# A change to a kernel

A Trainium2 kernel in raw Bass. Each change is traced through the code before it is run; then its result is given, and at the end why.

## The inputs

From the reference program:

~~~python
D_MODEL = 1024
BATCH = 1
SEQ = 256
DEPTH = 2
DEC_BATCH = 8
DEC_SEQ = 1
PAST_LEN = 2048
PAGE_SIZE = 128
S5_WIDTH = D_MODEL // 2
S5_GROUP = 16
S5_GROUPS = S5_WIDTH // S5_GROUP
S5_STATE = 64
GDN_HEAD_DIM = 128
GDN_WIDTH = D_MODEL // 2
GDN_HEADS = GDN_WIDTH // GDN_HEAD_DIM
GDN_CONV = 4
GDN_CHUNK = 64
QKV_WIDTH = 3 * GDN_WIDTH
D_FF = (7 * D_MODEL) // 2
N_EXPERTS = 8
TOP_K = 2
N_DENSE = (DEPTH + 1) // 2
N_MOE = DEPTH // 2
N_MOD = 6
NORM_EPS = 1e-6
L2_EPS = 1e-6
IN_SIZES = (S5_WIDTH, QKV_WIDTH, GDN_WIDTH, GDN_HEADS, GDN_HEADS, D_MODEL, D_MODEL)
IN_COLS = S5_WIDTH + QKV_WIDTH + GDN_WIDTH + 2 * GDN_HEADS + 2 * D_MODEL
kernel_name = 'hybrid_s5_gdn_adaln_moe_step'
~~~

The reference program's inputs, by name, type and shape:

~~~text
x_prompt: float32 [1, 256, 1024]
x_sample: float32 [8, 1, 1024]
c_prompt: float32 [1, 1024]
c_sample: float32 [8, 1024]
state_s5_re: float32 [2, 8, 32, 64]
state_s5_im: float32 [2, 8, 32, 64]
state_gdn: float32 [2, 8, 4, 128, 128]
state_conv: float32 [2, 8, 3, 1536]
g_mix: float32 [2, 1024]
g_ffn: float32 [2, 1024]
g_final: float32 [1024]
w_ada: float32 [2, 1024, 6144]
b_ada: float32 [2, 6144]
w_in: float32 [2, 1024, 4616]
s5_lambda_re: float32 [2, 32, 64]
s5_lambda_im: float32 [2, 32, 64]
s5_log_dt: float32 [2, 32]
s5_b_re: float32 [2, 32, 64, 16]
s5_b_im: float32 [2, 32, 64, 16]
s5_c_re: float32 [2, 32, 16, 64]
s5_c_im: float32 [2, 32, 16, 64]
s5_d: float32 [2, 512]
w_s5_glu: float32 [2, 512, 2048]
gdn_conv_w: float32 [2, 4, 1536]
gdn_a_log: float32 [2, 4]
gdn_dt_bias: float32 [2, 4]
gdn_norm_w: float32 [2, 128]
w_gdn_out: float32 [2, 512, 1024]
w_out: float32 [2, 1024, 1024]
w_ffn_gate_up: float32 [1, 1024, 7168]
w_ffn_down: float32 [1, 3584, 1024]
w_router: float32 [1, 1024, 8]
b_router: float32 [1, 8]
w_exp_gate_up: float32 [1, 8, 1024, 7168]
w_exp_down: float32 [1, 8, 3584, 1024]
~~~

## The kernel

This version passes the check below. Parts that the changes do not touch are left out, as marked.

~~~python
import math
from contextlib import ExitStack
import numpy as np
import concourse.bass as bass
from concourse import mybir
ALU = mybir.AluOpType
ACT = mybir.ActivationFunctionType
AX = mybir.AxisListType
F32 = mybir.dt.float32
F32R = mybir.dt.float32r
I32 = mybir.dt.int32
P = 128
D = 1024
SEQ = 256
NB = 8
N = SEQ + NB
KD = D // P
DEPTH = 2
S5W = D // 2
G5, C5, ST = 32, 16, 64
UT = S5W // P
JT = G5 * ST // P
HD = 128
NH = 4
QT = 3 * NH
TAPS = 4
HALF = SEQ // 2
NC = SEQ // HALF
# ... lines 29 to 35 stand in the diff
RING = 7
SPL = 4
ADA_T = 6 * D // P
ADA_S = KD * 2
# ... lines 40 to 51 left out
OUT_S, OUT_POOL = KD * NH // SLOT + KD, 5
UP_S, DOWN_S = 2 * FT * KD // SLOT, FT * KD // SLOT
FFN_S = UP_S + DOWN_S
MIX0_END = ADA_S * (2 + len(ADA_IN[0])) + MIX_S
# ... lines 56 to 62 stand in the diff
               ("lam_re", JT), ("lam_im", JT), ("log_dt", JT), ("a_log", NH), ("dt_bias", NH), ("g_final", KD),
               ("b_router", NE), ("quad", 4)):
    COLS[_n] = (_at, _w)
    _at += _w
NCOL = _at
MASKS = ["ident", "upper", "strict", "blk", "blkT", "lev0", "lev1", "lev2"]
BASE = 16
def trunk_program(nc, x_in, c_in, cols_in, masks_in, iota_in, sel_in, bpk_in, cpk_in, bt_in, s5s_in, gdn_in, conv_in,
                  wab_in, wr_in, w_in, y_out, s5_out, gdnp_out, gdns_out, conv_out):
    with ExitStack() as ctx:
        def sb(name, shape, dt=F32):
            return ctx.enter_context(nc.sbuf_tensor(name, shape, dt))
        sems = {}
        def sem(name):
            if name not in sems:
                sems[name] = ctx.enter_context(nc.semaphore(name))
            return sems[name]
        xT = sb("xT", [P, KD, N])
        hT = sb("hT", [P, KD, N])
        slab = sb("slab", [P, QT * (3 + N) + QT * N])
# ... lines 83 to 85 left out
        ring = sb("ring", [P, RING, SLOT * P])
# ... lines 87 to 90 left out
        cols = sb("cols", [P, DEPTH, NCOL])
        masks = sb("masks", [P, len(MASKS), P])
        selw = sb("selw", [P, NE, NE])
# ... lines 94 to 96 left out
        whi = sb("whi", [P, SPL, SLOT * P], F32R)
        wlo = sb("wlo", [P, SPL, SLOT * P], F32R)
        s5s = sb("s5s", [P, DEPTH, JT, 2, NB])
        conv0 = sb("conv0", [P, DEPTH, QT, NB, 3])
        wab = sb("wab", [P, DEPTH, KD, 2 * NH])
        wr = sb("wr", [P, KD, NE])
# ... lines 103 to 124 left out
        ywt = sb("ywt", [P, 1])
        bank = [ctx.enter_context(nc.psum_tensor(f"bank{b}", [P, 512], F32)) for b in range(8)]
        where = lambda t: nc.lookup_mls(t).memorylocations[0].addr
        arena_at, slab_at = where(arena), where(slab)
        def over(name, shape, base, at, dt=F32R):
            return nc.alloc_sbuf_tensor_at(name, shape, dt, offset=base + 4 * at)
# ... lines 131 to 133 left out
        ident, upper, strict, blk, blkT = (masks[:, i, :] for i in range(5))
        def ar(at, *shape):
            n = int(np.prod(shape))
            v = arena[:, at:at + n]
            if len(shape) == 2:
                return v.rearrange("p (a b) -> p a b", b=shape[1])
            if len(shape) == 3:
                return v.rearrange("p (a b c) -> p a b c", b=shape[1], c=shape[2])
            return v
        B1 = 1024
# ... lines 144 to 161 left out
        s0 = ar(5 * B1, NH * NB, P)
# ... lines 163 to 176 left out
        mg, lg = over("mg", [P, KD, N], slab_at, NH * (3 + N) + 4), over("lg", [P, KD, N], where(hT), 0)
        upairs = ((where(bpk), 0, where(ckk), 0), (where(cpk), 0, where(bt), 0), (arena_at, 12 * B1, arena_at, 13 * B1))
        usplit = [(over(f"uhi{i}", [P, SLOT * P], a, b), over(f"ulo{i}", [P, SLOT * P], c, e))
                  for i, (a, b, c, e) in enumerate(upairs)]
# ... lines 181 to 191 stand in the diff
        dsel = over("dsel", [P, 3, PAIR], arena_at, at_e + 4 * CH + D + N)
        dw = ar(at_e + 4 * CH + D + N + 3 * PAIR, 3, CAP)
        iota = ar(at_e + 4 * CH + D + N + 3 * PAIR + 3 * CAP, PASSES * CAP)
# ... lines 195 to 218 left out
        def taken(eng, name):
# ... lines 220 to 225 stand in the diff
        stream = Stream()
        def weights(pe):
            r = stream.pos % RING
            if stream.blk == 0:
                pe.wait_ge(landed[r], 16 * (stream.pos // RING + 1))
# ... lines 231 to 235 left out
        def mm(pe, out, rhs, start, stop):
            first = stream.blk == 0
# ... lines 238 to 249 left out
        def takes(eng, ins, name):
# ... lines 251 to 273 stand in the diff
                body(e, e, e // 2, e, e % 2, None)
            body.finish(NE)
            eng.wait_ge(sem("cnt_done"), 1)
            most = eng.value_load(cnt[0:1, 0:1])
            with eng.If(most > CAP):
                with eng.Fori(1, PASSES) as a:
                    body.begin(a * (NE + 1), a * (NP + 1), a)
                    with eng.Fori(0, NP) as i:
                        for s in range(2):
                            body(a * NE + i * 2 + s, a * (NE + 1) + i * 2 + s, a * (NP + 1) + i, i * 2 + s, s, a)
# ... lines 284 to 293 stand in the diff
            for step, n in UNITS.items():
# ... lines 295 to 312 left out
        def _(pe):
# ... lines 314 to 321 left out
                        ins.then_inc(sem("spl_used"), SPL - 1)
# ... lines 323 to 747 left out
                        ins.then_inc(sem("spl_used"), 1)
                return ins
            def dense():
                drained()
                BODY = 4 * RING
                with pe.Fori(0, UP_S // BODY) as it:
                    for s in range(BODY):
                        f, half = s // 2, s % 2
                        pe.wait_ge(sem("lo_done"), it * BODY + (s + 1))
                        if half == 0:
                            pe.wait_ge(sem("act_done"), it * (BODY // 2) + f if f >= 2 else it * (BODY // 2 - 1 + f) + 1)
# ... lines 759 to 764 left out
                        if half:
                            ins.then_inc(sem("up_full"), 1)
                for m in range(KD):
                    if m >= 2:
                        pe.wait_ge(sem("down_taken"), m - 1)
                    for k in range(FT):
                        b = m * FT + k
                        s, i = UP_S + b // SLOT, b % SLOT
                        if i == 0:
                            pe.wait_ge(sem("lo_done"), s + 1)
                        if m == 0 and k % 2 == 0:
                            pe.wait_ge(sem("al_done"), k + 2)
                        ins = split_product(bank[4 + m % 2][:, 0:N], lambda t: t[:, s % SPL, i * P:(i + 1) * P],
                                            ahi[:, k, :], alo[:, k, :], k == 0, k == FT - 1, i == 0)
                    ins.then_inc(sem("down_full"), 1)
# ... lines 780 to 786 stand in the diff
                    pe.wait_ge(sem("h_act"), 2 * KD + k + 1)
# ... lines 788 to 810 left out
                        ins = pe.matmul(o, upper[0:m, 0:m], rt[0:m, g, :], start=g == 0, stop=True)
# ... lines 812 to 829 stand in the diff
                    pe.wait_ge(sem("down_taken"), g * KD + (KD + m - 1))
                    pe.matmul(bank[4 + m % 2][:, 0:N], yh[:, m * P:(m + 1) * P], dcT[:, :], start=True, stop=False)
                    pe.matmul(bank[4 + m % 2][:, 0:N], yl[:, m * P:(m + 1) * P], dcT[:, :],
# ... lines 833 to 843 stand in the diff
                                pe.wait_ge(sem("ye_done"), g * 2 + m // 4 + 1)
# ... lines 845 to 853 left out
                                ins.then_inc(sem("down_full"), 1)
                        if t == 0:
                            ins.then_inc(sem("smp_full"), 1)
# ... lines 857 to 896 stand in the diff
                        pe.wait_ge(sem("dw_done"), g * 3 + 3)
                        pe.wait_ge(sem("down_taken"), g * KD + 2 * KD - 1)
                        for t in range(3):
# ... lines 900 to 923 stand in the diff
            mixer(1)
# ... lines 925 to 932 left out
        def _(sp):
            def segment(n0, n1, before, gone, each):
                def load(n, at=None):
                    sp.dma_start(ring[:, n % RING, :], w_in[n if at is None else at]).then_inc(landed[n % RING], 16)
# ... lines 937 to 944 left out
                for n in range(n0 + RING * (whole + 1), n1):
                    sp.wait_ge(sem(gone), each + n - n0 - RING + 1)
                    load(n)
            def mixer_slot(l, n0, n1):
                def wait(n):
                    if n == n1 - 1:
                        filled(sp, ("wo", l, KD - 1))
                    else:
                        sp.wait_ge(used, (MIX0_END - 1) * l + n - n0 + 1)
                return wait
            first = ADA_S + RING
            for n in range(first):
                if n >= RING:
                    sp.wait_ge(used, n - RING + 1)
                sp.dma_start(ring[:, n % RING, :], w_in[n]).then_inc(landed[n % RING], 16)
            sp.dma_start(cpk[:, :, :, :], cpk_in[0]).then_inc(sem("c5_in"), 16)
# ... lines 961 to 970 stand in the diff
            m1 = mixer_slot(1, FFN0_END, MIX1_END)
            for n in range(MIX1_END, MIX1_END + RING):
                m1(n - RING)
# ... lines 974 to 982 stand in the diff
            sp.wait_ge(sem("cnt_done"), 1)
            most = sp.value_load(cnt[0:1, 0:1])
            with sp.If(most > CAP):
# ... lines 986 to 988 left out
            for k in range(0, KD, 2):
                sp.wait_ge(sem("y_done"), k + 2)
                sp.dma_start(y_out[:, k:k + 2, :], hT[:, k:k + 2, :]).then_inc(sem("y_out"), 16)
            sp.wait_ge(sem("y_out"), 16 * KD // 2)
        @block.scalar
        def _(act):
            act.dma_start(cT[:, :, :], c_in).then_inc(ld["c"], 16)
            act.dma_start(cols[:, :, :], cols_in).then_inc(ld["cols"], 16)
            act.dma_start(xT[:, :, :], x_in).then_inc(ld["x"], 16)
# ... lines 998 to 1043 left out
            def mixer(l):
# ... lines 1045 to 1054 left out
                for m in range(UT + S5_STEPS):
# ... lines 1056 to 1066 left out
                    if UT <= m < UT + QT:
                        taken(act, name)
                        act.activation(cv[:, m - UT, 0:SEQ], raw[:, m - UT, 0:SEQ], ACT.Copy,
                                       scale=col(l, "conv_w", m - UT, 1)).then_inc(sem("tap_done"), 1)
                    if m == UT:
                        act.wait_ge(sem("tab_half"), l + 1)
                        act.activation(sinT[:, :, 1, 0:HALF // 2], sinT[:, :, 0, 0:HALF // 2], ACT.Copy,
                                       scale=-1.0).then_inc(sem("tab_done"), 1)
# ... lines 1075 to 1202 left out
            def high(r, land, m, count):
                act.wait_ge(landed[r], land)
                act.wait_ge(sem("spl_used"), count)
                act.activation(whi[:, m % SPL, :], ring[:, r, :], ACT.Copy).then_inc(sem("hi_done"), 1)
# ... lines 1207 to 1224 left out
            def dense_tile(it, f):
                act.wait_ge(sem("up_full"), it * (BODY // 2) + (f + 1))
                act.wait_ge(sem("act_done"), it * (BODY // 2) + (f + 1))
                act.activation(sg[:, f % 2, :], bank[2 * (f % 2)][:, 0:N], ACT.Silu).then_inc(sem("silu_done"), 1)
                act.wait_ge(sem("act_done"), it * (BODY // 2) + (f + 2))
                act.activation(ahi[:, bass.ds(it * (BODY // 2) + f, 1), :], sg[:, f % 2:f % 2 + 1, :],
                               ACT.Copy).then_inc(sem("ah_done"), 1)
# ... lines 1232 to 1243 left out
            root_next()
# ... lines 1245 to 1254 stand in the diff
            act.activation(ini[:, 1:2], ones[:, 0:1], ACT.Exp)
            shift(1, 24, 2)
            act.wait_ge(sem("pad_done"), 1)
            for g in range(3):
                m = P if g < 2 else NB
                for half in range(2):
                    name = ("ht", g, half)
                    ps = filled(act, name)
                    gives(act.activation(hth[0:m, g, 512 * half:512 * half + 512], ps[0:m, :], ACT.Copy), name)
# ... lines 1264 to 1282 stand in the diff
                    self.rows(g)
                def spilled(self):
                    act.wait_ge(sem("x_spill"), (KD + 2) * (PASSES - 1))
# ... lines 1286 to 1309 stand in the diff
            root(5)
        @block.vector
        def _(v):
# ... lines 1313 to 1489 left out
            def s5_samples(l):
# ... lines 1491 to 1497 stand in the diff
                A = [bc(c_(i).rearrange("p (u a) -> p u a", a=4)[:, :, :, None], W) for i in (12, 13, 16, 17)]
                sr, si = quads(s5s[:, l, :, 0, :]), quads(s5s[:, l, :, 1, :])
# ... lines 1500 to 1553 left out
            def conv_samples(l):
                W = [P, QT, NB]
                wv = lambda t: bc(col(l, "conv_w", QT * t, QT)[:, :, None], W)
# ... lines 1557 to 1563 stand in the diff
                    tt(e, src, wv(t), ALU.mult)
# ... lines 1565 to 1805 left out
            def mixer(l):
# ... lines 1807 to 1863 left out
                for m in range(KD):
                    name = ("go", l, m)
                    takes(v, v.tensor_tensor(hT[:, m, :], gates[:, KD + m, :], filled(v, name)[:, 0:N], ALU.mult), name)
                    v.tensor_tensor(hT[:, m, :], hT[:, m, :], gates[:, m, :], ALU.add).then_inc(sem("merged"), 1)
# ... lines 1868 to 1874 left out
                for m in range(KD):
                    residual(lambda m: (filled(v, ("wo", l, m)), lambda ins: gives(ins, ("wo", l, m))), 16, "x_mix",
# ... lines 1877 to 1884 stand in the diff
                    e = tmp[:, 0, 0:NB]
# ... lines 1886 to 1897 left out
            def route():
# ... lines 1899 to 1901 left out
                for g in range(3):
# ... lines 1903 to 1909 stand in the diff
                tt(before, other, mine, ALU.is_gt)
                tt(same, other, mine, ALU.is_equal)
                tt(same, same, bc(selw[:, None, :, :], W), ALU.mult)
# ... lines 1913 to 1916 left out
                v.tensor_tensor(rtx[:, 6:9, :], lg, bc(rtx[:, 9, 0:3, None], [P, 3, NE]),
                                ALU.subtract).then_inc(sem("sel_done"), 1)
# ... lines 1919 to 1945 left out
            class Experts:
# ... lines 1947 to 1954 left out
                def choose(self, e, a):
                    for t in range(3):
                        m = P if t < 2 else NB
                        for s in range(2):
                            p1 = pick[0:m, 0, t, bass.ds(e + s, 1)]
# ... lines 1960 to 1973 stand in the diff
                    v.tensor_tensor(acc[:, m, :], acc[:, m, :], bank[4 + m % 2][:, 0:N],
                                    ALU.add).then_inc(sem("down_taken"), 1)
                def begin(self, g, pg, a):
                    if a is not None:
# ... lines 1978 to 1988 stand in the diff
                def end(self, g, a):
# ... lines 1990 to 1992 left out
                    v.wait_ge(sem("down_taken"), g * KD + 2 * KD)
# ... lines 1994 to 2003 left out
                def onto(self, k, src):
                    return v.scalar_tensor_tensor(xT[:, k, 0:SEQ], src, mods[:, 1, 40 + k, 0:1], xT[:, k, 0:SEQ],
                                                  ALU.mult, ALU.add)
                def early(self, k):
                    if k == 0:
                        xs, e, gate = self.samples()
                        d(v.tensor_tensor(e, acc[:, :, SEQ:N], gate, ALU.mult))
                        d(v.tensor_tensor(xs, xs, e, ALU.add))
                    d(self.onto(k, acc[:, k, 0:SEQ]))
                def finish(self, g):
# ... lines 2014 to 2018 left out
                    for k in range(KD):
                        v.wait_ge(sem("down_full"), g * KD + (KD + k + 1))
                        self.onto(k, bank[LAST[k]][:, 0:SEQ]).then_inc(sem("x_ffn"), 1)
                    v.wait_ge(sem("x_ffn"), 2 * KD)
                    v.tensor_copy(ini[:, 3:4], e[:, 0, 0:1]).then_inc(sem("down_taken"), KD)
                def spilled(self):
# ... lines 2025 to 2060 stand in the diff
            def low(m, count):
                v.wait_ge(sem("hi_done"), count)
                v.tensor_tensor(wlo[:, m % SPL, :], ring[:, (low.base + m) % RING, :], whi[:, m % SPL, :].bitcast(F32),
                                ALU.subtract).then_inc(sem("lo_done"), 1)
            low.base = MIX0_END
            def hidden_low(k):
                v.wait_ge(sem("hh_done"), k + 2)
                v.wait_ge(sem("h_scaled"), KD + k + 1)
                v.scalar_tensor_tensor(hl[:, k, 0:SEQ], hT[:, k, 0:SEQ], mods[:, 0, 24 + k, 0:1],
                                       hh[:, k, 0:SEQ].bitcast(F32), ALU.add, ALU.subtract).then_inc(sem("hl_done"), 1)
            def hidden(k):
                if k == 0:
                    v.wait_ge(sem("hh_done"), 1)
                    v.tensor_tensor(hl[:, :, SEQ:N], hT[:, :, SEQ:N], hh[:, :, SEQ:N].bitcast(F32),
                                    ALU.subtract).then_inc(sem("hl_done"), 1)
                else:
                    hidden_low(k - 1)
            v.tensor_copy(ini[:, 2:3], rstd[:, 0:1]).then_inc(sem("act_done"), 1)
# ... lines 2079 to 2085 left out
                v.wait_ge(sem("silu_done"), it * (BODY // 2) + (f + 1))
                v.tensor_tensor(sg[:, f % 2, :], sg[:, f % 2, :], bank[2 * (f % 2) + 1][:, 0:N],
                                ALU.mult).then_inc(sem("act_done"), 1)
# ... lines 2089 to 2099 left out
                v.wait_ge(sem("down_full"), m + 1)
                return bank[4 + m % 2], lambda ins: ins.then_inc(sem("down_taken"), 1)
            done = 0
            for s in range(UP_S + LAG, FFN_S):
# ... lines 2104 to 2116 left out
                if s == UP_S + 24:
                    s5_gain_imag(1)
                while done < KD and (FT * (done + 1) - 1) // SLOT + SPL <= s - UP_S:
# ... lines 2120 to 2126 stand in the diff
            rounds_of(v, Experts())
            v.wait_ge(sem("end_full"), 1)
            d(mean_root(bank[4], 4, D))
# ... lines 2130 to 2136 left out
        def _(pool):
            def p(ins):
                then(pool, ins, "p")
# ... lines 2140 to 2168 left out
            def layer(l):
# ... lines 2170 to 2205 left out
                for h in range(NH):
# ... lines 2207 to 2209 left out
                    part, eg = s0[:, NB * h:NB * h + NB, :], rowb[:, 0, NB * h:NB * h + NB, None]
# ... lines 2211 to 2215 left out
                pool.dma_start(gdns_out[l], s0).then_inc(sem("gs_out"), 16)
                pool.wait_ge(sem("gs_out"), 16 * (l + 1))
            def out_low(l, i):
                pool.wait_ge(sem("ohi_done"), OUT_S * l + i + 1)
                hi, lo = gsplit[i % len(gsplit)]
                pool.tensor_tensor(lo[:, :], ring[:, out_at(l, i) % RING, :], hi[:, :].bitcast(F32),
                                   ALU.subtract).then_inc(sem("olo_pool"), 1)
# ... lines 2223 to 2226 left out
            p(pool.memset(pick[:, :, :, :], -1.0))
# ... lines 2228 to 2233 stand in the diff
                pool.wait_ge(sem(n), 32)
def _blocks(w):
    K, M = w.shape
    return w.reshape(K // P, P, M // P, P).transpose(2, 0, 1, 3)
def _slots(blocks):
    n = blocks.shape[0]
    return blocks.reshape(n // SLOT, SLOT, P, P).transpose(0, 2, 1, 3).reshape(n // SLOT, P, SLOT * P)
def _flat(tiles):
    return tiles.reshape(-1, P, P)
def _pairs(w):
    b = _blocks(w)
    h = b.shape[0] // 2
    return _flat(np.stack([b[:h], b[h:]], axis=1))
# ... lines 2247 to 2249 left out
def _const():
# ... lines 2251 to 2258 left out
    masks = np.stack([m[n] for n in MASKS], axis=1).astype(np.float32)
    iota = np.broadcast_to(np.arange(PASSES * CAP, dtype=np.float32), (P, PASSES * CAP)).copy()
    sel = np.broadcast_to((np.arange(NE)[None, :] < np.arange(NE)[:, None]).astype(np.float32), (P, NE, NE)).copy()
    return masks, iota, sel
def layouts(i):
    L = range(DEPTH)
    x = np.concatenate([i["x_prompt"][0], i["x_sample"][:, 0]], axis=0)
    c = np.concatenate([i["c_prompt"], i["c_sample"]], axis=0)
    masks, iota, sel = _const()
    feat = lambda v: v.reshape(-1, P).T
    row = lambda v: np.broadcast_to(v[None, :], (P, v.shape[0]))
    cols = []
    for l in L:
        dt = np.repeat(i["s5_log_dt"][l], ST)
        parts = dict(g_mix=feat(i["g_mix"][l]), g_ffn=feat(i["g_ffn"][l]), b_ada=feat(i["b_ada"][l]),
# ... lines 2274 to 2278 left out
        cols.append(np.concatenate([parts[n] for n in COLS], axis=1))
    cols = np.stack(cols, axis=1)
# ... lines 2281 to 2283 left out
    for part, (bn, cn) in enumerate((("s5_b_re", "s5_c_re"), ("s5_b_im", "s5_c_im"))):
# ... lines 2285 to 2296 left out
    wab = np.stack([i["w_in"][l][:, ab:ab + 2 * NH].reshape(KD, P, 2 * NH).transpose(1, 0, 2) for l in L], axis=1)
    wr = i["w_router"][0].reshape(KD, P, NE).transpose(1, 0, 2)
# ... lines 2299 to 2301 left out
    parts = [ada(0, 0)]
    for l in L:
# ... lines 2304 to 2313 left out
        for step, n in UNITS.items():
            m = LATE.get(step, 0)
            parts += [fills[k:k + n], late[at:at + m]]
            k, at = k + n, at + m
        parts += [_slots(_flat(_blocks(i["w_gdn_out"][l]))), _slots(_flat(_blocks(i["w_out"][l])))]
# ... lines 2319 to 2326 stand in the diff
                conv=conv, wab=wab, wr=wr, w=w)
# ... lines 2328 to 2350 left out
~~~

## The check

Each version is built for the chip and then run in the instruction-level simulator with its race detector on. The run must end, and the outputs must be finite and agree with the reference within bounds. A version can fail by a data race, a semaphore race, a deadlock, NaN or inf, wrong values, a read of memory that it has not written, or a refusal by the build. The simulator fills memory that was never written with NaN and refuses most reads of bytes that still belong to an earlier tile. The race detector takes semaphore waits and drains, with what follows from them, as order. Queue order serves between TensorE's matmuls and transposes, except in the row-tile case below; on another engine it does not order a compute instruction's write after an earlier compute instruction's read, whatever the distance. It also counts as data races, when nothing orders them, two engines on one PSUM bank and 32-partition quadrant, reads included; two matmuls from different row tiles of one tiling mode into one bank and quadrant; and two Pool instructions in which different Q7 cores both read or both write the same 16 partitions, the cores being counted from each operand's start partition. A wait on an engine's compute instruction covers its earlier compute instructions. Most reads of SBUF or PSUM bytes last written under another tensor's name are refused, padding included.

## Change 1, to the kernel above

~~~diff
--- before.py
+++ after.py
@@ -29,7 +29,7 @@
 FF = 7 * D // 2
 FT = FF // P
 NE = 8
-CAP = 128
+CAP = 96
 PASSES = -(-N // CAP)
 EPS = 1e-6
 SLOT = 8
@@ -56,7 +56,11 @@
 FFN0_END = MIX0_END + FFN_S
 MIX1_END = FFN0_END + ADA_S * (1 + len(ADA_IN[1])) + MIX_S
 CH = 512
-NCH = FF // CH
+BAT = 4
+NCH = FT // BAT
+ERING = 12
+CT = P // 32
+YP = 2
 COLS = {}
 _at = 0
 for _n, _w in (("g_mix", KD), ("g_ffn", KD), ("b_ada", ADA_T), ("s5_d", UT), ("conv_w", TAPS * QT), ("gdn_w", 1),
@@ -181,11 +185,12 @@
         hth, htl = over("hth", [P, 3, D], slab_at, 0), over("htl", [P, 3, D], where(bpk), 0)
         acc = cv[:, 0:KD, :]
         PAIR = 2 * CAP
-        gh, gl = over("gh", [P, KD, PAIR], where(hT), 0), over("gl", [P, KD, PAIR], arena_at, 0)
-        eh, el = over("eh", [P, FT, CAP], arena_at, 2 * B1), over("el", [P, FT, CAP], arena_at, 2 * B1 + FT * CAP)
-        at_e = 2 * B1 + 2 * FT * CAP
-        erow = ar(at_e, 2, CH)
-        srow = ar(at_e + 2 * CH, 2, CH)
+        gx = over("gx", [P, KD, PAIR], where(hT), 0, F32)
+        ea = ar(2 * B1, FT, CAP)
+        at_e = 2 * B1 + FT * CAP
+        srow = ar(at_e, 2, BAT, CAP)
+        ys = ar(at_e + 2 * BAT * CAP, KD, CAP)
+        ring2 = over("ring2", [P, ERING - RING, SLOT * P], where(whi), 0, F32)
         yh = over("yh", [P, D], arena_at, at_e + 4 * CH)
         yl = over("yl", [P, D], slab_at, QT * (3 + N) + KD * N + 4)
         dcT = over("dcT", [P, N], arena_at, at_e + 4 * CH + D)
@@ -220,6 +225,7 @@
             b, _, n = group[name]
             eng.wait_ge(free[b], n)
         landed = [sem(f"landed{r}") for r in range(RING)]
+        landed2 = [sem(f"landed2_{r}") for r in range(ERING - RING)]
         used = sem("slots_used")
         class Stream:
             pos, blk, owed = 0, 0, False
@@ -251,23 +257,25 @@
             gives(ins, name)
             b, _, n = group[name]
             eng.wait_ge(free[b], n)
-        LOADS = ("x", "c", "cols", "masks", "iota", "sel", "s5s", "conv0", "wab", "wr")
+        LOADS = ("x", "c", "cols", "masks", "iota", "route", "states", "wab")
         for b in range(8):
             sem(f"full{b}")
         ld = {n: sem(f"in_{n}") for n in LOADS}
         block = ctx.enter_context(nc.Block())
         WARM = {("ffn", 0): 11, ("mix", 1): 7, ("ffn", 1): 12}
-        TURN = 6
         LAG = SPL - 1
-        ROWS = 2
-        COMBINE = range(3, 11)
-        DCT = 11
+        BACK = 1
+        ROWS = 3
+        COMBINE = range(4, 12)
+        DCT = 12
         LAST = (0, 1, 2, 3, 5, 6, 7, 0)
         EARLY = range(24, 24 + 4 * KD, 4)
         GATHER = range(UP_S + 6, UP_S + 14, 2)
         NP = NE // 2
         def both(b):
-            return b[:, :].rearrange("p (a b) -> p a b", b=PAIR)
+            return b[:, 0:2 * PAIR].rearrange("p (a b) -> p a b", b=PAIR)
+        def four(b):
+            return b[:, 0:BAT * CAP].rearrange("p (a b) -> p a b", b=CAP)
         def rounds_of(eng, body):
             body.begin(0, 0, None)
             for e in range(NE):
@@ -284,10 +292,20 @@
                     body.end(a * (NE + 1) + NE, a)
                 body.spilled()
         ADAS = [(0, 0)] + ADA_IN[0] + [ADA_LATE[0]] + ADA_IN[1] + [ADA_LATE[1]]
-        def silu_after(m):
-            return [c for c in range(NCH) if m == KD * (c + 1) + SPL - 1]
-        def turned_after(m):
-            return [c for c in range(NCH) if m == KD * (c + 1) + TURN + SPL]
+        def batch_after(m):
+            return [c for c in range(NCH) if m == 2 * BAT * (c + 1)]
+        def half_down_after(m):
+            return [p for p in range(KD // YP) if m == UP_S + FT * YP // SLOT * (p + 1)]
+        def place(m):
+            p = m % ERING
+            return ring[:, (MIX1_END + p) % RING, :] if p < RING else ring2[:, p - RING, :]
+        def place_sem(m):
+            p = m % ERING
+            return landed[(MIX1_END + p) % RING] if p < RING else landed2[p - RING]
+        def place_count(q, m):
+            p = m % ERING
+            before = len([n for n in range(MIX1_END) if n % RING == (MIX1_END + p) % RING]) if p < RING else 0
+            return q * (16 * FFN_S // ERING) + 16 * (before + m // ERING + 1)
         Y_AFTER = [7, 11, 15]
         def unit_at(l, u):
             at, k = (FFN0_END if l else ADA_S) + UT + S5_STEPS + ADA_S * len(ADA_IN[l]), 0
@@ -780,7 +798,7 @@
                 pe.wait_ge(sem("down_taken"), KD)
                 stream.pos += FFN_S
             def experts_setup():
-                pe.wait_ge(ld["wr"], 16)
+                pe.wait_ge(ld["route"], 32)
                 pe.wait_ge(sem("h_smp"), 4)
                 ps = [open_bank(pe, ("rl", g)) for g in range(3)]
                 for k in range(KD):
@@ -812,18 +830,22 @@
                 close(ins, ("rank",))
                 drained()
             class Experts:
-                def gather(self, i, pg, sets=2):
+                def gather(self, i, pg):
                     if i == 0:
                         pe.wait_ge(sem("dsel_done"), pg * 1 + 1)
-                    if i >= sets:
-                        pe.wait_ge(sem("gh_done"), pg * 4 + (i - sets + 1))
-                        pe.wait_ge(sem("gl_done"), pg * 4 + (i - sets + 1))
                     for m in (2 * i, 2 * i + 1):
-                        for part, src in enumerate((hth, htl)):
-                            for t in range(3):
-                                ins = pe.matmul(bank[2 * (i % sets) + part][:, PAIR * (m % 2):PAIR * (m % 2) + PAIR],
-                                                src[:, t, m * P:(m + 1) * P], dsel[:, t, :], start=t == 0, stop=t == 2)
+                        for t in range(3):
+                            for src in (hth, htl):
+                                ins = pe.matmul(bank[i][:, PAIR * (m % 2):PAIR * (m % 2) + PAIR],
+                                                src[:, t, m * P:(m + 1) * P], dsel[:, t, :], start=t == 0 and src is hth,
+                                                stop=t == 2 and src is htl)
                     ins.then_inc(sem("gather_full"), 1)
+                def turn(self, q, p):
+                    pe.wait_ge(sem("e_ys"), q * (KD // YP) + p + 1)
+                    for m in range(YP * p, YP * p + YP):
+                        ins = pe.transpose(bank[4 + m // 4][0:CAP, P * (m % 4):P * (m % 4) + P], ys[:, m, :], ident)
+                    if YP * (p + 1) % 4 == 0:
+                        ins.then_inc(sem("ye_full"), 1)
                 def combine(self, m, g):
                     if m == 0:
                         pe.wait_ge(sem("ye_done"), g * 2 + 2)
@@ -833,11 +855,12 @@
                               start=False, stop=True).then_inc(sem("down_full"), 1)
                 def begin(self, g, pg, a):
                     for i in range(4):
-                        self.gather(i, pg, 3 if a is None else 2)
+                        self.gather(i, pg)
                 def end(self, g, a):
                     for m in range(KD):
                         self.combine(m, g)
                 def finish(self, g):
+                    self.turn(NE - 1, KD // YP - 1)
                     for t, (n0, n1) in enumerate(((SEQ, N), (0, SEQ))):
                         for m in range(KD):
                             if t == 0 and m % 4 == 0:
@@ -857,40 +880,31 @@
                 def spilled(self):
                     pass
                 def __call__(self, q, g, pg, e, sub, a):
-                    expert(self, q, g, pg, sub)
-            def expert(self, q, g, pg, sub):
-                base = FFN_S
+                    expert(self, q, g, pg, sub, a)
+            def expert(self, q, g, pg, sub, a):
+                def emptied(c):
+                    if a is not None or q or c >= 2:
+                        pe.wait_ge(sem("act_done"), q * NCH + (FT + 1 + max(c - 1, 0)))
+                def product(out, w, b, x, first, last):
+                    for j in range(CT):
+                        ins = pe.matmul(out[32 * j:32 * j + 32, :], w[:, b * P + 32 * j:b * P + 32 * j + 32], x,
+                                        start=first, stop=last)
+                    return ins
                 if sub == 0:
-                    pe.wait_ge(sem("gh_done"), pg * 4 + 4)
-                    pe.wait_ge(sem("gl_done"), pg * 4 + 4)
+                    pe.wait_ge(sem("gx_done"), pg * 4 + 4)
                 mine = slice(CAP * sub, CAP * sub + CAP)
-                def turn(c):
-                    pe.wait_ge(sem("act_done"), q * NCH + (FT + 1 + c + 1))
-                    if c == 0:
-                        pe.wait_ge(sem("dcT_done"), q * 1 + 1)
-                    if c >= 2:
-                        pe.wait_ge(sem("turned_done"), q * NCH + (c - 1))
-                    for t in range(CH // P):
-                        ins = pe.transpose(bank[4 + c % 2][:, CAP * t:CAP * t + CAP], erow[0:CAP, c % 2, t * P:(t + 1) * P],
-                                           ident[0:CAP, 0:CAP])
-                    ins.then_inc(sem("turned_full"), 1)
                 for s in range(UP_S):
-                    c, k = s // KD, s % KD
-                    pe.wait_ge(sem("lo_done"), q * FFN_S + (base + s + 1))
-                    if k == 0 and c >= 2:
-                        pe.wait_ge(sem("act_done"), q * NCH + (FT + 1 + c - 1))
-                    w = [t[:, s % SPL, :] for t in (whi, wlo)]
-                    o = [bank[2 * (c % 2) + half][0:CAP, :] for half in range(2)]
-                    for n, (x, part) in enumerate(((gh, 0), (gh, 1), (gl, 0))):
-                        for half in range(2):
-                            ins = pe.matmul(o[half], x[:, k, mine], w[part][:, CH * half:CH * half + CH],
-                                            start=k == 0 and n == 0, stop=k == KD - 1 and n == 2)
-                            if n == 0 and half == 0:
-                                ins.then_inc(sem("spl_used"), 1)
-                    if k == KD - 1:
-                        ins.then_inc(sem("up_full"), 1)
-                    if k == TURN and c:
-                        turn(c - 1)
+                    f, half = s // 2, s % 2
+                    c = f // BAT
+                    pe.wait_ge(place_sem(s), place_count(q, s))
+                    if s % (2 * BAT) == 0:
+                        emptied(c)
+                    o = bank[2 * (c % 2) + half][:, CAP * (f % BAT):CAP * (f % BAT) + CAP]
+                    for k in range(KD):
+                        ins = product(o, place(s), k, gx[:, k, mine], k == 0, k == KD - 1)
+                    ins.then_inc(sem("e_used"), 1)
+                    if a is None and s == BACK and not (q == 0):
+                        self.turn(q - 1, KD // YP - 1)
                     if s in COMBINE:
                         self.combine(s - COMBINE[0], g)
                     if s == DCT:
@@ -900,24 +914,28 @@
                             m = P if t < 2 else NB
                             ins = pe.transpose(bank[4][0:CAP, P * t:P * t + m], dw[0:m, t, :], ident[0:m, 0:m])
                         ins.then_inc(sem("dcT_full"), 1)
-                for s in range(DOWN_S):
-                    m = UP_S + s
-                    pe.wait_ge(sem("lo_done"), q * FFN_S + (base + m + 1))
-                    if s % (CH // P) == 0:
-                        pe.wait_ge(sem("turned_done"), q * NCH + (s // (CH // P) + 1))
-                    w = [t[:, m % SPL, :] for t in (whi, wlo)]
-                    for n, (x, part) in enumerate(((eh, 0), (eh, 1), (el, 0))):
-                        for half in range(2):
-                            ins = pe.matmul(bank[6 + half][0:CAP, :], x[:, s, :], w[part][:, CH * half:CH * half + CH],
-                                            start=s == 0 and n == 0, stop=s == FT - 1 and n == 2)
-                            if n == 0 and half == 0:
-                                ins.then_inc(sem("spl_used"), 1)
-                            if s == FT - 1 and n == 2:
-                                ins.then_inc(sem("ye_full"), 1)
-                    if s == TURN:
-                        turn(NCH - 1)
-                    if sub and UP_S + s in GATHER:
-                        self.gather(GATHER.index(UP_S + s), pg + 1)
+                for m in range(KD):
+                    if m % YP == 0 and (a is not None or q or m > YP):
+                        pe.wait_ge(sem("e_ys"), q * (KD // YP) + (m // YP - 1))
+                    for k in range(FT):
+                        b = m * FT + k
+                        s, i = UP_S + b // SLOT, b % SLOT
+                        if i == 0:
+                            pe.wait_ge(place_sem(s), place_count(q, s))
+                        if m == 0 and k % BAT == 0:
+                            pe.wait_ge(sem("act_done"), q * NCH + (FT + 1 + k // BAT + 1))
+                        ins = product(bank[6 + m // YP % 2][:, CAP * (m % YP):CAP * (m % YP) + CAP], place(s), i, ea[:, k, :],
+                                      k == 0, k == FT - 1)
+                        if i == SLOT - 1:
+                            ins.then_inc(sem("e_used"), 1)
+                            for p in half_down_after(s - BACK):
+                                if p == 0:
+                                    pe.wait_ge(sem("dcT_done"), q * 1 + 1)
+                                self.turn(q, p)
+                            if sub and s in GATHER:
+                                self.gather(GATHER.index(s), pg + 1)
+                if a is not None:
+                    self.turn(q, KD // YP - 1)
             mixer(0)
             rms(("ffn", 0))
             dense()
@@ -961,10 +979,10 @@
             sp.dma_start(bt[:, :, :, :], bt_in[0]).then_inc(sem("bt_in"), 16)
             sp.dma_start(bpk[:, :, :, :], bpk_in[0]).then_inc(sem("b_in"), 16)
             sp.dma_start(wab[:, :, :, :], wab_in).then_inc(ld["wab"], 16)
-            sp.dma_start(s5s[:, :, :, :, :], s5s_in).then_inc(ld["s5s"], 16)
-            sp.dma_start(conv0[:, :, :, :, :], conv_in).then_inc(ld["conv0"], 16)
-            sp.dma_start(selw[:, :, :], sel_in).then_inc(ld["sel"], 16)
-            sp.dma_start(wr[:, :, :], wr_in).then_inc(ld["wr"], 16)
+            sp.dma_start(s5s[:, :, :, :, :], s5s_in).then_inc(ld["states"], 16)
+            sp.dma_start(conv0[:, :, :, :, :], conv_in).then_inc(ld["states"], 16)
+            sp.dma_start(selw[:, :, :], sel_in).then_inc(ld["route"], 16)
+            sp.dma_start(wr[:, :, :], wr_in).then_inc(ld["route"], 16)
             segment(first, MIX0_END, lambda n: sp.wait_ge(used, n + 1), "slots_used", first)
             segment(MIX0_END, FFN0_END, mixer_slot(0, 0, MIX0_END), "lo_done", 0)
             segment(FFN0_END, MIX1_END, lambda n: sp.wait_ge(sem("lo_done"), n - MIX0_END + 1), "slots_used", MIX0_END - 1)
@@ -974,9 +992,9 @@
                 sp.dma_start(ring[:, n % RING, :], w_in[n]).then_inc(landed[n % RING], 16)
             def expert_weights(q, e, s0, s1):
                 for s in range(s0, s1):
-                    sp.wait_ge(sem("lo_done"), q * FFN_S + (FFN_S + s - RING + 1))
-                    r = (MIX1_END + s) % RING
-                    sp.dma_start(ring[:, r, :], w_in[e * FFN_S + (MIX1_END + s)]).then_inc(landed[r], 16)
+                    if not (s0 and s < ERING):
+                        sp.wait_ge(sem("e_used"), q * FFN_S + (s - ERING + 1))
+                    sp.dma_start(place(s), w_in[e * FFN_S + (MIX1_END + s)]).then_inc(place_sem(s), 16)
             expert_weights(0, 0, RING, FFN_S)
             for e in range(1, NE):
                 expert_weights(e, e, 0, FFN_S)
@@ -1245,10 +1263,6 @@
             for k in range(KD):
                 act.wait_ge(sem("x_mix"), KD + k + 1)
                 act.activation(xsq[:, k, :], xT[:, k, :], ACT.Square).then_inc(sem("sq_done"), 1)
-                if k >= KD - LAG:
-                    s = k - (KD - LAG)
-                    n = MIX1_END + s
-                    high(n % RING, 16 * (n // RING + 1), s, FFN_S + s + 1)
             act.wait_ge(sem("gs_out"), 32)
             act.dma_start(iota, iota_in).then_inc(ld["iota"], 16)
             root(4)
@@ -1264,19 +1278,18 @@
             act.wait_ge(sem("sel_done"), 1)
             act.activation(rtx[:, 6:9, :], rtx[:, 6:9, :], ACT.Exp).then_inc(sem("rexp_done"), 1)
             class Experts:
-                def gathered(self, i, pg, sets=2):
+                def gathered(self, i, pg):
                     act.wait_ge(sem("gather_full"), pg * 4 + (i + 1))
-                    act.activation(gh[:, 2 * i:2 * i + 2, :], both(bank[2 * (i % sets)]),
-                                   ACT.Copy).then_inc(sem("gh_done"), 1)
+                    act.activation(gx[:, 2 * i:2 * i + 2, :], both(bank[i]), ACT.Copy).then_inc(sem("gx_done"), 1)
                 def rows(self, g):
                     act.wait_ge(sem("ywt_done"), g + 1)
                     for half in range(2):
                         act.wait_ge(sem("ye_full"), g * 2 + (half + 1))
-                        act.activation(yh[:, 512 * half:512 * half + 512], bank[6 + half][:, :], ACT.Copy,
-                                       scale=ywt[:, 0:1]).then_inc(sem("yh_done"), 1)
+                        act.activation(yh[0:CAP, 512 * half:512 * half + 512], bank[4 + half][0:CAP, :], ACT.Copy,
+                                       scale=ywt[0:CAP, 0:1]).then_inc(sem("yh_done"), 1)
                 def begin(self, g, pg, a):
                     for i in range(4):
-                        self.gathered(i, pg, 3 if a is None else 2)
+                        self.gathered(i, pg)
                 def end(self, g, a):
                     self.rows(g)
                 def finish(self, g):
@@ -1286,24 +1299,20 @@
                 def __call__(self, q, g, pg, e, sub, a):
                     expert(self, q, g, pg, e, sub, a)
             def expert(self, q, g, pg, e, sub, a):
-                for m in range(FFN_S):
-                    n = MIX1_END + m
-                    if not (a is None and e == 0 and m < LAG):
-                        high(n % RING, q * (16 * FFN_S // RING) + 16 * (n // RING + 1), m, q * FFN_S + (FFN_S + m + 1))
-                    for c in silu_after(m):
-                        act.wait_ge(sem("up_full"), q * NCH + (FT + c + 1))
-                        act.wait_ge(sem("act_done"), q * NCH + (FT + 1 + c - 1))
-                        act.activation(srow[0:CAP, c % 2, :], bank[2 * (c % 2)][0:CAP, :],
-                                       ACT.Silu).then_inc(sem("silu_done"), 1)
-                    for c in turned_after(m):
-                        act.wait_ge(sem("turned_full"), q * NCH + (c + 1))
-                        act.activation(eh[:, 4 * c:4 * c + 4, :],
-                                       bank[4 + c % 2][:, 0:4 * CAP].rearrange("p (a b) -> p a b", b=CAP),
-                                       ACT.Copy).then_inc(sem("eh_done"), 1)
+                for m in range(FFN_S + 1):
+                    for c in batch_after(m):
+                        act.wait_ge(sem("e_used"), q * FFN_S + m)
+                        if not (a is None and q == 0 and c < 2):
+                            act.wait_ge(sem("act_done"), q * NCH + (FT + 1 + c - 1))
+                        act.activation(srow[:, c % 2, :, :], four(bank[2 * (c % 2)]), ACT.Silu).then_inc(sem("silu_done"), 1)
+                    for p in half_down_after(m):
+                        act.wait_ge(sem("e_used"), q * FFN_S + m)
+                        act.activation(ys[:, YP * p:YP * p + YP, :],
+                                       bank[6 + p % 2][:, 0:YP * CAP].rearrange("p (a b) -> p a b", b=CAP), ACT.Copy).then_inc(sem("e_ys"), 1)
                     if m == ROWS:
                         self.rows(g)
-                    if sub and m - LAG in GATHER:
-                        self.gathered(GATHER.index(m - LAG), pg + 1)
+                    if sub and m - 1 in GATHER:
+                        self.gathered(GATHER.index(m - 1), pg + 1)
             rounds_of(act, Experts())
             root_next()
             squares("x_ffn", KD)
@@ -1491,7 +1500,7 @@
                 name = ("bus", l)
                 ps = filled(v, name)[:, 0:2 * JT * NB].rearrange("p (u c a b) -> p u c a b", c=2, a=4, b=NB)
                 if l == 0:
-                    v.wait_ge(ld["s5s"], 16)
+                    v.wait_ge(ld["states"], 32)
                 W = [P, UT, 4, NB]
                 quads = lambda t: t.rearrange("p (u a) b -> p u a b", a=4)
                 a, b, e = (sx[:, i, :].rearrange("p (u a b) -> p u a b", a=4, b=NB) for i in range(3))
@@ -1557,7 +1566,7 @@
                 o = cv[:, :, SEQ:N]
                 e = sx[:, 0, 0:QT * NB].rearrange("p (i b) -> p i b", b=NB)
                 if l == 0:
-                    v.wait_ge(ld["conv0"], 16)
+                    v.wait_ge(ld["states"], 32)
                 tt(o, conv0[:, l, :, :, 0], wv(0), ALU.mult)
                 for t in range(1, TAPS):
                     src = conv0[:, l, :, :, t] if t < 3 else raw[:, :, 3 + SEQ:3 + N]
@@ -1877,8 +1886,6 @@
                              mods[:, l], [m])
                     if 1 <= m <= 3:
                         out_low(8 + m)
-                    if l and m >= KD - LAG:
-                        low(m - (KD - LAG), FFN_S + m - (KD - LAG) + 1)
             def residual(src, at, done, mod, tiles=range(KD)):
                 for m in tiles:
                     ps, mark = src(m)
@@ -1903,7 +1910,7 @@
                     m = P if g < 2 else NB
                     name = ("rl", g)
                     takes(v, v.tensor_tensor(lg[0:m, g], filled(v, name)[0:m, 0:NE], br[0:m], ALU.add), name)
-                v.wait_ge(ld["sel"], 16)
+                v.wait_ge(ld["route"], 32)
                 W = [P, 3, NE, NE]
                 before, same = ar(at_e, 3, NE, NE), ar(at_e + CH, 3, NE, NE)
                 mine, other = bc(lg[:, :, :, None], W), bc(lg[:, :, None, :], W)
@@ -1960,14 +1967,11 @@
                             ins = v.tensor_scalar(dsel[0:m, t, CAP * s:CAP * s + CAP], self.columns(m, a), p1, None,
                                                   ALU.is_equal)
                     ins.then_inc(sem("dsel_done"), 1)
-                def gathered(self, i, pg, sets=2):
-                    v.wait_ge(sem("gather_full"), pg * 4 + (i + 1))
-                    v.tensor_copy(gl[:, 2 * i:2 * i + 2, :], both(bank[2 * (i % sets) + 1])).then_inc(sem("gl_done"), 1)
                 def rows(self, g):
                     for half in range(2):
                         i = slice(512 * half, 512 * half + 512)
                         v.wait_ge(sem("yh_done"), g * 2 + (half + 1))
-                        v.scalar_tensor_tensor(yl[:, i], bank[6 + half][:, :], ywt[:, 0:1], yh[:, i].bitcast(F32),
+                        v.scalar_tensor_tensor(yl[0:CAP, i], bank[4 + half][0:CAP, :], ywt[0:CAP, 0:1], yh[0:CAP, i].bitcast(F32),
                                                ALU.mult, ALU.subtract).then_inc(sem("ye_done"), 1)
                 def add(self, m, g):
                     v.wait_ge(sem("down_full"), g * KD + (KD + m + 1))
@@ -1978,11 +1982,9 @@
                         v.memset(acc, 0.0).then_inc(sem("acc_zero"), 1)
                         v.wait_ge(sem("acc_zero"), a)
                     self.choose(0, a)
-                    for i in range(4):
-                        self.gathered(i, pg, 3 if a is None else 2)
                     v.memset(ywt[:, :], 0.0).then_inc(sem("ywt_done"), 1)
                     for half in range(2):
-                        v.memset(bank[6 + half][0:CAP, :], 0.0).then_inc(sem("ye_full"), 1)
+                        v.memset(bank[4 + half][0:CAP, :], 0.0).then_inc(sem("ye_full"), 1)
                     if a is None:
                         route_weights()
                     self.weigh(0, a)
@@ -2025,36 +2027,26 @@
                     pass
                 def __call__(self, q, g, pg, e, sub, a):
                     expert(self, q, g, pg, e, sub, a)
-            four = lambda b: b[:, 0:4 * CAP].rearrange("p (a b) -> p a b", b=CAP)
             def expert(self, q, g, pg, e, sub, a):
                 for m in range(FFN_S):
-                    if not (a is None and e == 0 and m < LAG):
-                        low(m, q * FFN_S + (FFN_S + m + 1))
-                    for c in silu_after(m):
+                    for c in batch_after(m):
                         v.wait_ge(sem("silu_done"), q * NCH + (FT + c + 1))
-                        v.tensor_tensor(erow[0:CAP, c % 2, :], srow[0:CAP, c % 2, :], bank[2 * (c % 2) + 1][0:CAP, :],
+                        v.tensor_tensor(ea[:, BAT * c:BAT * c + BAT, :], srow[:, c % 2, :, :], four(bank[2 * (c % 2) + 1]),
                                         ALU.mult).then_inc(sem("act_done"), 1)
-                    for c in turned_after(m):
-                        v.wait_ge(sem("eh_done"), q * NCH + (c + 1))
-                        i = slice(4 * c, 4 * c + 4)
-                        v.tensor_tensor(el[:, i, :], four(bank[4 + c % 2]), eh[:, i, :].bitcast(F32),
-                                        ALU.subtract).then_inc(sem("turned_done"), 1)
                     if m == ROWS + 1:
                         self.rows(g)
-                    if m == DCT + LAG:
+                    if m == DCT + 1:
                         v.wait_ge(sem("dcT_full"), q * 1 + 1)
-                        v.tensor_reduce(ywt[:, 0:1], bank[4][:, 0:N], AX.X, ALU.max).then_inc(sem("ywt_done"), 1)
-                        v.tensor_scalar(dcT[:, :], bank[4][:, 0:N], 0.0, None, ALU.is_gt).then_inc(sem("dcT_done"), 1)
-                    if m - LAG in COMBINE:
-                        self.add(m - LAG - COMBINE[0], g)
+                        v.tensor_reduce(ywt[0:CAP, 0:1], bank[4][0:CAP, 0:N], AX.X, ALU.max).then_inc(sem("ywt_done"), 1)
+                        v.tensor_scalar(dcT[0:CAP, :], bank[4][0:CAP, 0:N], 0.0, None, ALU.is_gt).then_inc(sem("dcT_done"), 1)
+                    if m - 1 in COMBINE:
+                        self.add(m - 1 - COMBINE[0], g)
                     if a is None and e == NE - 1 and m in EARLY:
                         self.early(EARLY.index(m))
                     if m == UP_S:
                         self.weigh(e + 1, a)
                         if sub:
                             self.choose(e + 1, a)
-                    if sub and m - LAG in GATHER:
-                        self.gathered(GATHER.index(m - LAG), pg + 1)
             v.memset(ones[:, :], 1.0).then_inc(sem("ones_done"), 1)
             v.wait_ge(ld["masks"], 16)
             mixer(0)
@@ -2120,7 +2112,6 @@
                     residual(down, 40, "x_ffn", mods[:, 0], [done])
                     done += 1
             residual(down, 40, "x_ffn", mods[:, 0], range(done, KD))
-            low.base = MIX1_END
             mixer(1)
             norm(1, "ffn", "g_ffn", 24)
             route()
@@ -2228,6 +2219,8 @@
             p(pool.memset(hth[:, 2, :].bitcast(F32), 0.0))
             p(pool.memset(htl[:, 2, :].bitcast(F32), 0.0))
             p(pool.memset(dcT[:, :].bitcast(F32), 0.0))
+            p(pool.memset(yh[:, :].bitcast(F32), 0.0))
+            p(pool.memset(yl[:, :].bitcast(F32), 0.0))
             p(pool.memset(dsel[:, 2, :].bitcast(F32), 0.0))
             pool.memset(acc, 0.0).then_inc(sem("pad_done"), 1)
             for n in ("cv_out", "s5_out", "sp_out"):
@@ -2319,8 +2312,7 @@
         if l == 0:
             parts += [_slots(_pairs(i["w_ffn_gate_up"][0])), _slots(_flat(_blocks(i["w_ffn_down"][0])))]
     for e in range(NE):
-        parts += [i["w_exp_gate_up"][0, e].reshape(KD, P, 2, NCH, CH).transpose(3, 0, 1, 2, 4).reshape(UP_S, P, 2 * CH),
-                  i["w_exp_down"][0, e].reshape(DOWN_S, P, D)]
+        parts += [_slots(_pairs(i["w_exp_gate_up"][0, e])), _slots(_flat(_blocks(i["w_exp_down"][0, e])))]
     w = np.concatenate(parts, axis=0)
     c = np.concatenate([_fm(c), np.zeros((P, KD, 32 - c.shape[0]), np.float32)], axis=2)
     return dict(x=_fm(x), c=c, cols=cols, masks=masks, iota=iota, sel=sel, bpk=bpk, cpk=cpk, bt=bt, s5s=s5, gdn=gdn,
~~~

### Trace

1. The diff in order.
- Constants: CAP 128→96, BAT=4, NCH=FT//BAT=7, ERING=12, CT=4, YP=2.
- Arena: `gx` (F32 over hT), `ea`, `srow`, `ys`, and `ring2` over whi replace gh, gl, eh, el, erow. at_e falls from 9216 to 4736, which moves yh, dcT, dsel, dw and iota.
- Semaphores: landed2_* are new, and four load names merge into "route" and "states". TURN goes and BACK is new; ROWS, COMBINE, DCT change; `both`, `four`, `place*` are new or edited.
- PE: gather uses banks 0..3, `turn` banks 4/5, up products banks 0..3 in 32-column tiles, down products banks 6/7.
- SP: loads wait on e_used over a 12-place ring.
- ACT/DVE: high/low splitting goes; batches, ys copies and rows from banks 4/5 come in.
- Pool: memsets of yh and yl. Host: gate/up through `_pairs`, down through `_blocks`.

2. Sizes. UP_S=56, DOWN_S=28, FFN_S=84, and 84/12=7 exactly. PASSES=ceil(264/96)=3, so iota holds 288 columns, at least 264.
Arena floats: ea 2048..4736; srow 4736..5504; ys 5504..6272; yh 6784..7808; dcT to 8072; dsel to 8648; dw to 8936; iota to 9224. These are disjoint, and all end below the former end of 14088.

3. Does the lower placement hit live data? s0 is 5120..9216. iota's DMA follows `act.wait_ge(sem("gs_out"), 32)`. Pool itself waits `gs_out` 16*(l+1) before its memsets. route's `before`/`same` (4736, 5248) and the later dsel share no bytes. Other arena residents (lines 144-161 and 163-176) are left out, so this closes only for s0.

4. ring2. Five slots are 20480 bytes from whi; whi is 16384 and wlo is allocated next, so the rest falls in wlo. The first ring2 load is s=7, after `m1(n - RING)` at n=MIX1_END+6, which is `filled(sp, ("wo", l, KD - 1))`. PE's split products of mixer 1 come before that, and the prefetch into whi by `high`/`low` is deleted on both engines. The area is free.

5. Load counts. For q=0, s=7..11 has no wait, and s=12 waits e_used>=1, which is place 0 consumed. For q=1, s=0 waits 84-11=73: slots 0..72 are done, and 72%12=0 is the last user. place_count for p<7 is 16*(before + m//12 + 1), and each expert adds 7 loads per place: q*16*7. Each reload follows consumption, so one semaphore never has two loads in flight. e_used rises 56 times in up and 28 in down (i==7), 84 in all. The ring closes.

6. Merged loads. Each merged semaphore gets two DMAs and every printed wait asks for 32, so no partial sum can pass.

7. Gather. Bank i holds two 192-column groups. `start` is true only for t==0 with hth, `stop` on the last htl. The second group's start clears bits of a finished group, which is harmless. ACT copies into gx under its own name, with dtype F32 matching ring. The prefetch runs at s=62,64,66,68. By then down m=0 has waited act_done through batch 6, so banks 0..3 are read out. gx is overwritten after gather_full, which follows all up products of the pair. The next sub==0 waits gx_done pg*4+4.

8. Up products. s=2f+half, bank 2*(c%2)+half, columns 96*(f%4) up to 384. The four tiles have outputs at partitions 0/32/64/96 and K=128, so they differ only in column tile. Per the Trainium skill on PSUM, start clears bank × quadrant, and groups in one quadrant run one after another. Queue order serves, as there is one row tile.

9. Batch semaphores. The act_done base is 1+28=29. At c=2, q=0 PE waits 30 (batch 0 done); c=6 waits 34 (batch 4). Is c=0 of q=1 short, since batch 6 also used banks 0/1? PE waits 7+29=36, all seven batches. ACT waits only 35 before refilling srow[0], last used by batch 6. It also waits e_used>=92, and PE issued those products after 36. That closes. ea is rewritten only after e_used>=92, so PE's earlier reads are finished.

10. Down products. b=m*28+k; m=0,1 end at b=55, slot 62, e_used 63. half_down_after gives 63, 70, 77, 84. ACT's loop runs to 84 inclusive, so p=3 is served. For bank 6 at m=4, PE waits e_ys>=1; at q=1, m=0 it waits 3 (p=2, bank 6), and at m=2 it waits 4 (p=3, bank 7). All correct.

11. Turn. PE turns p=0,1,2 at slots 64, 71, 78, and p=3 at s=1 of the next expert, in `finish`, or at the end of a spilled expert. Can PE and ACT block each other? At slot 64 PE needs e_ys p=0, and ACT needs e_used 63, already given. At ACT m=63 the ys copy precedes the gathered copy, whose gather PE issued at s=62. No cycle appears. Bank 4 is rewritten only after dcT_done q+1, which covers DVE's earlier adds on banks 4 and 5. ys is rewritten after e_used q*84+63, past the previous turn.

12. Rows and combine. ye_full is 2 from begin plus 2 per expert, so rows(1) waits 3 and 4, matching turns 1 and 3 of expert 0. ACT does rows at m=3, DVE at m=4, and PE combines at s=4..11 after ye_done g*2+2. DCT at 12 follows down_taken through m=6. yh, yl and dcT rows 96..127 are never written in the rounds. Pool's memsets supply zeros under the same names before pad_done, so no NaN enters K=128. ywt and banks 4/5 are read only on 0:96. In `finish`, LAST skips bank 4, which points to bank 4 for the sample part; m=0 waits ye_done g*2+1, after both reads of bank 4. The bank line is left out.

13. Removed waits. DVE `begin` no longer waits gather_full before memsetting banks 4/5. Could ACT still be reading an ("ht") bank? htl is the remainder of PSUM minus hth. Only DVE can form it, as Pool has no PSUM port, and it needs ACT's hth first. Gather waits only dsel_done and drained, which indicates that htl precedes `choose`. The rank product read by DVE follows all of PE's setup writes. The exact waits stand in left-out lines, so this is likely closed but not fully printed.

14. Spilled rounds and `finish`. Gather for pair 4 leaves ACT readers on banks 0..3. `finish` first calls turn(7,3), waiting e_ys 32, which ACT gives after its m=69 copy, so banks 0..3 are free for LAST. Spilled gather waits dsel_done, posted by DVE after its finish reads.

15. Host layout. `_pairs` gives [FT,2,KD] blocks, so slot 2f+half holds k=0..7. Down block m*28+k matches b. Transpose outputs [96,128] fit bank[4+m//4]. Values agree with the old product, now in full fp32.

16. No fault follows from the printed lines. The riskiest new accesses are the bank 4/5 memset without gather_full and the lowered arena area, both partly resting on left-out lines. The riskiest printed one, srow[0] at a new expert, is closed by `pe.wait_ge(sem("act_done"), ...)` in `emptied(0)`. The forecast is a pass, with a data race as the main remaining risk.

Verdict before the run: it passes the check (chance of passing: 73 in 100).

### Result

The version failed with a data race.

~~~text
RaceCondition: Single-core race (core 0)
READ(slab) without proper synchronization with prior op WRITE(slab) which is DVE instruction #1411, but this READ is only synchronized with DVE instructions through #1410.
Prior Instruction I-42256 : DVE TensorTensor wait:S[down_full]>=72 out=[dt.float32@slab_set+5052:[[6372, 128], [1, 264]]] in=[dt.float32@slab_set+5052:[[6372, 128], [1, 264]], dt.float32@bank5_set:[[512, 128], [1, 264]]] op=AluOpType.add  update:S[down_taken]++1
Current Instruction I-42264 : DVE TensorTensor out=[dt.float32@tmp_set:[[528, 128], [1, 64]]] in=[dt.float32@slab_set+3460:[[6372, 128], [264, 8], [1, 8]], dt.float32@mods_set+793:[[864, 128], [9, 8], [1, 8]]] op=AluOpType.mult  update:S[v]++1
~~~

## Trying a fix

The prior instruction is `add(7, 7)`: 7*8+16 gives its wait, `down_full` 72, and it writes `acc[:, 7, :]` from bank5. The current one is the first multiply of `early(0)`, reading `acc[:, :, SEQ:N]` into `tmp` at m=24. Between them, `dcT_full` follows PE waits through m=6 only (#1410). Batch 1's `silu_done` brings no more. At c=2, ACT waits for batch 0, done at m=8, while the add stands at m=12. The change removed `low(m, ...)` and the turned waits, likely the order used before. A repair needs a DVE wait covering the last add. `down_taken` then is 8+8*8=72. `early` at k=0 is the one place that reads these sums; `end` waits already, and each following `add` is ordered through PE.

~~~diff
--- before.py
+++ after.py
@@ -2009,4 +2009,5 @@
                 def early(self, k):
                     if k == 0:
+                        v.wait_ge(sem("down_taken"), (NE + 1) * KD)
                         xs, e, gate = self.samples()
                         d(v.tensor_tensor(e, acc[:, :, SEQ:N], gate, ALU.mult))
~~~

The dense layer gives `down_taken` 8 and the eight sets of adds give 64, so 72 is reached exactly by `add(7, 7)`, which stands earlier in DVE's own queue: no deadlock. The `KD` posted in `finish` comes after this wait, so it cannot race with it. Later `early` calls inherit the order. The remaining risk is a second fault in `finish` or the spilled rounds, reached only after this point and resting partly on left-out lines. Chance of passing: 80 in 100.

The patched version passed the check.

The pass bears out the missing DVE wait; the patched version was not run on a chip. The patch cures the fault for the check: `down_taken` at 72 includes the last add. "the one place that reads these sums" is false: later `early(k)` calls read `acc[:, k, 0:SEQ]`, and they follow the same wait. It gives up only the freedom to start this read before that add is done. No printed line shows another place to mend.

## Why change 1 failed

The deciding rule is the check's: a DVE read needs a wait or a drain that covers the earlier DVE write, since place in DVE's queue does not count as order.

The old kernel had a return path. `low(14)` followed the add (then at m=13), PE waited on its `lo_done`, `high(18)` waited on `spl_used`, and `low(18)` waited on `hi_done`.

The Trainium skill's VectorE page agrees that the pipeline flush after each DVE op does not suffice, but measured that one intervening DVE op removes the stale read. Four stand here: the reduce, `dcT` and two batches.

On a chip. Only the checker objects to this; by the code and the pages no harm to the result on a chip follows (not run).

The trace in hindsight. No step visited `early`. Step 12 came nearest: "DCT at 12 follows down_taken through m=6". That figure is right and shows `add(7)` uncovered, but the step never asked who reads `acc` next. Its "ywt and banks 4/5 are read only on 0:96" is false: `add` reads `bank[4 + m % 2][:, 0:N]` on all 128 partitions. That is harmless, since `combine` writes all of them.

Step 4 noted that `high`/`low` were deleted and checked only whether the memory was free. Step 13, headed "Removed waits", treated only `begin`, so DVE's per-slot `hi_done` wait was taken to protect nothing but the split buffers.

The condition `if a is None and e == NE - 1 and m in EARLY` and the `FT + 1 + c - 1` in the silu wait would have shown it. Step 9 computed this same lag ("c=2, q=0 PE waits 30 (batch 0 done)") and applied such lags to the PSUM banks and `srow` alone.

Step 16's "No fault follows from the printed lines" is therefore false, although it named a race as the main risk.

To carry over. When a change deletes a per-slot handshake between engines, list the pairs of accesses to the same bytes on one engine, at least one of them a write, that its return wait happened to cover. For each pair that queue order does not serve, find the last remaining wait or drain and the exact instruction it reaches.
